# Prologue scheduling: order of the first up-projection weight splits on the Scalar and GpSimd queues, and the length of the PE warm-up runs

A Trainium2 kernel in raw Bass, reviewed for correctness before it was run.

## The reference

~~~python
import jax, jax.numpy as jnp
from jax import lax
import numpy as np
D_MODEL = 1024
BATCH = 1
SEQ = 2048
DEPTH = 1
DEC_BATCH = 1
DEC_SEQ = 512
PAST_LEN = 128
N_MIXERS = 4
D_FF = 4 * D_MODEL
EPS = 1e-6
POOL_WINDOWS = (2, 4, 8, 16)
N_POOL_GROUPS = len(POOL_WINDOWS)
POOL_GROUP = D_MODEL // N_POOL_GROUPS
CONV_WIDTH = 31
SGU_WIDTH = D_MODEL
SGU_HEADS = 4
SGU_HEAD_DIM = SGU_WIDTH // SGU_HEADS
SGU_CHUNK = 128
FNET_GROUPS = 4
FNET_GROUP = D_MODEL // FNET_GROUPS
N_POOL_LAYERS = (DEPTH - 0 + N_MIXERS - 1) // N_MIXERS
N_CONV_LAYERS = (DEPTH - 1 + N_MIXERS - 1) // N_MIXERS
N_SGU_LAYERS = (DEPTH - 2 + N_MIXERS - 1) // N_MIXERS
N_FNET_LAYERS = (DEPTH - 3 + N_MIXERS - 1) // N_MIXERS
kernel_name = "interleaved_pool_conv_sgu_fourier_encoder"
def rms_norm(x, g):
    xf = x.astype(jnp.float32)
    y = xf * lax.rsqrt(jnp.mean(xf * xf, axis=-1, keepdims=True) + EPS)
    return (y * g.astype(jnp.float32)).astype(x.dtype)
def layer_norm(x, g, b):
    xf = x.astype(jnp.float32)
    mu = jnp.mean(xf, axis=-1, keepdims=True)
    xc = xf - mu
    var = jnp.mean(xc * xc, axis=-1, keepdims=True)
    y = xc * lax.rsqrt(var + EPS) * g.astype(jnp.float32) + b.astype(jnp.float32)
    return y.astype(x.dtype)
def pool_mixer(h, w, scale):
    B, S, D = h.shape
    hf = h.astype(jnp.float32)
    cs = jnp.concatenate([jnp.zeros((B, 1, D), jnp.float32), jnp.cumsum(hf, axis=1)], axis=1)
    t = jnp.arange(S)
    outs = []
    for g, win in enumerate(POOL_WINDOWS):
        lo = jnp.maximum(t - win // 2, 0)
        hi = jnp.minimum(t + win // 2, S)
        sl = slice(g * POOL_GROUP, (g + 1) * POOL_GROUP)
        csg = cs[:, :, sl]
        cnt = (hi - lo).astype(jnp.float32)[None, :, None]
        mean = (jnp.take(csg, hi, axis=1) - jnp.take(csg, lo, axis=1)) / cnt
        outs.append(mean - hf[:, :, sl])
    d = jnp.stack(outs, axis=2).astype(h.dtype)
    y = jnp.einsum('bsgc,gce->bsge', d, w).reshape(B, S, D)
    return y * scale
def conv_mixer(h, w_in, b_in, dw, dw_b, ln_g, ln_b, w_out, b_out):
    a = jnp.einsum('bsd,de->bse', h, w_in) + b_in
    val, gate = jnp.split(a, 2, axis=-1)
    g = val * jax.nn.sigmoid(gate)
    pad = CONV_WIDTH // 2
    c = lax.conv_general_dilated(
        g, dw[:, None, :], window_strides=(1,), padding=[(pad, pad)],
        dimension_numbers=('NWC', 'WIO', 'NWC'), feature_group_count=D_MODEL) + dw_b
    c = jax.nn.silu(layer_norm(c, ln_g, ln_b))
    return jnp.einsum('bsd,de->bse', c, w_out) + b_out
def sgu_mixer(h, w_in, b_in, ln_g, ln_b, ws, bs, w_out, b_out):
    B, S, _ = h.shape
    z = jax.nn.gelu(jnp.einsum('bsd,de->bse', h, w_in) + b_in)
    u, v = jnp.split(z, 2, axis=-1)
    v = layer_norm(v, ln_g, ln_b)
    v = v.reshape(B, S // SGU_CHUNK, SGU_CHUNK, SGU_HEADS, SGU_HEAD_DIM)
    v = jnp.einsum('hqp,bcphd->bcqhd', ws, v) + bs.T[:, :, None]
    y = u * v.reshape(B, S, SGU_WIDTH)
    return jnp.einsum('bse,ed->bsd', y, w_out) + b_out
def fourier_mixer(h, w_out, b_out):
    B, S, D = h.shape
    hg = h.astype(jnp.float32).reshape(B, S, FNET_GROUPS, FNET_GROUP)
    f = jnp.fft.fftn(hg, axes=(1, 3), norm='ortho').real.astype(h.dtype).reshape(B, S, D)
    return jnp.einsum('bsd,de->bse', f, w_out) + b_out
def sqrelu_mlp(h, w_up, w_down):
    a = jax.nn.relu(jnp.einsum('bsd,df->bsf', h, w_up))
    return jnp.einsum('bsf,fd->bsd', a * a, w_down)
def trunk(x, norm_mix_g, norm_mlp_g, w_up, w_down, final_norm_g,
          pool_w, pool_scale,
          conv_w_in, conv_b_in, conv_dw, conv_dw_b, conv_ln_g, conv_ln_b, conv_w_out, conv_b_out,
          sgu_w_in, sgu_b_in, sgu_ln_g, sgu_ln_b, sgu_ws, sgu_bs, sgu_w_out, sgu_b_out,
          fnet_w_out, fnet_b_out):
    for i in range(DEPTH):
        m, j = i % N_MIXERS, i // N_MIXERS
        h = rms_norm(x, norm_mix_g[i])
        if m == 0:
            y = pool_mixer(h, pool_w[j], pool_scale[j])
        elif m == 1:
            y = conv_mixer(h, conv_w_in[j], conv_b_in[j], conv_dw[j], conv_dw_b[j],
                           conv_ln_g[j], conv_ln_b[j], conv_w_out[j], conv_b_out[j])
        elif m == 2:
            y = sgu_mixer(h, sgu_w_in[j], sgu_b_in[j], sgu_ln_g[j], sgu_ln_b[j],
                          sgu_ws[j], sgu_bs[j], sgu_w_out[j], sgu_b_out[j])
        else:
            y = fourier_mixer(h, fnet_w_out[j], fnet_b_out[j])
        x = x + y
        x = x + sqrelu_mlp(rms_norm(x, norm_mlp_g[i]), w_up[i], w_down[i])
    return rms_norm(x, final_norm_g)
def setup_inputs(seed: int = 0) -> dict:
    key = jax.random.key(seed)
    ks = jax.random.split(key, 32)
    D = D_MODEL
    def nrm(k, shape, scale):
        return jax.random.normal(k, shape, jnp.float32) * scale
    def gain(k, shape):
        return 1.0 + 0.05 * jax.random.normal(k, shape, jnp.float32)
    return {
        "x_prompt": nrm(ks[0], (BATCH, SEQ, D), 1.0),
        "x_sample": nrm(ks[1], (DEC_BATCH, DEC_SEQ, D), 1.0),
        "norm_mix_g": gain(ks[2], (DEPTH, D)),
        "norm_mlp_g": gain(ks[3], (DEPTH, D)),
        "w_up": nrm(ks[4], (DEPTH, D, D_FF), D ** -0.5),
        "w_down": nrm(ks[5], (DEPTH, D_FF, D), D_FF ** -0.5),
        "final_norm_g": gain(ks[6], (D,)),
        "pool_w": nrm(ks[7], (N_POOL_LAYERS, N_POOL_GROUPS, POOL_GROUP, POOL_GROUP), POOL_GROUP ** -0.5),
        "pool_scale": gain(ks[8], (N_POOL_LAYERS, D)),
        "conv_w_in": nrm(ks[9], (N_CONV_LAYERS, D, 2 * D), D ** -0.5),
        "conv_b_in": nrm(ks[10], (N_CONV_LAYERS, 2 * D), 0.02),
        "conv_dw": nrm(ks[11], (N_CONV_LAYERS, CONV_WIDTH, D), CONV_WIDTH ** -0.5),
        "conv_dw_b": nrm(ks[12], (N_CONV_LAYERS, D), 0.02),
        "conv_ln_g": gain(ks[13], (N_CONV_LAYERS, D)),
        "conv_ln_b": nrm(ks[14], (N_CONV_LAYERS, D), 0.02),
        "conv_w_out": nrm(ks[15], (N_CONV_LAYERS, D, D), D ** -0.5),
        "conv_b_out": nrm(ks[16], (N_CONV_LAYERS, D), 0.02),
        "sgu_w_in": nrm(ks[17], (N_SGU_LAYERS, D, 2 * SGU_WIDTH), D ** -0.5),
        "sgu_b_in": nrm(ks[18], (N_SGU_LAYERS, 2 * SGU_WIDTH), 0.02),
        "sgu_ln_g": gain(ks[19], (N_SGU_LAYERS, SGU_WIDTH)),
        "sgu_ln_b": nrm(ks[20], (N_SGU_LAYERS, SGU_WIDTH), 0.02),
        "sgu_ws": nrm(ks[21], (N_SGU_LAYERS, SGU_HEADS, SGU_CHUNK, SGU_CHUNK), SGU_CHUNK ** -0.5),
        "sgu_bs": gain(ks[22], (N_SGU_LAYERS, SGU_HEADS, SGU_CHUNK)),
        "sgu_w_out": nrm(ks[23], (N_SGU_LAYERS, SGU_WIDTH, D), SGU_WIDTH ** -0.5),
        "sgu_b_out": nrm(ks[24], (N_SGU_LAYERS, D), 0.02),
        "fnet_w_out": nrm(ks[25], (N_FNET_LAYERS, D, D), D ** -0.5),
        "fnet_b_out": nrm(ks[26], (N_FNET_LAYERS, D), 0.02),
    }
def reference(x_prompt, x_sample, norm_mix_g, norm_mlp_g, w_up, w_down, final_norm_g,
              pool_w, pool_scale,
              conv_w_in, conv_b_in, conv_dw, conv_dw_b, conv_ln_g, conv_ln_b, conv_w_out, conv_b_out,
              sgu_w_in, sgu_b_in, sgu_ln_g, sgu_ln_b, sgu_ws, sgu_bs, sgu_w_out, sgu_b_out,
              fnet_w_out, fnet_b_out):
    params = (norm_mix_g, norm_mlp_g, w_up, w_down, final_norm_g,
              pool_w, pool_scale,
              conv_w_in, conv_b_in, conv_dw, conv_dw_b, conv_ln_g, conv_ln_b, conv_w_out, conv_b_out,
              sgu_w_in, sgu_b_in, sgu_ln_g, sgu_ln_b, sgu_ws, sgu_bs, sgu_w_out, sgu_b_out,
              fnet_w_out, fnet_b_out)
    y_prompt = trunk(x_prompt, *params)
    y_sample = trunk(x_sample, *params)
    return (y_prompt, y_sample)
_drawn_inputs = setup_inputs
def setup_inputs(seed=0):
    import zlib
    import numpy as np
    out = dict(_drawn_inputs(seed))
    spreads = {}
    factors = {}
    for name, (base, spread) in spreads.items():
        noise = np.random.default_rng([zlib.crc32(name.encode()), seed]).standard_normal(out[name].shape)
        drawn = base * np.exp(spread * noise) if base else spread * noise
        out[name] = __import__('jax').numpy.asarray(drawn.astype(out[name].dtype))
    for name, factor in factors.items():
        out[name] = (out[name] * factor).astype(out[name].dtype)
    return out
~~~

## The kernel before

This version passed the check below.

Parts that the change does not touch are left out, as marked.

~~~python
from contextlib import ExitStack
import concourse.bass as bass
from concourse import mybir
from concourse.alu_op_type import AluOpType as ALU
P = 128
D = 1024
F = 4096
GT = 512
GROUPS = 5
EPS = 1e-6
WINDOWS = 4
WC = D // WINDOWS
CT = WC // P
HALO = 8
HT = GT + 2 * HALO
NORMS = GT // P + 1
FC = 256
CHUNKS = F // FC
FT = FC // P
DT = D // P
TT = GT // P
HALF = 512
NH = D // HALF
OUTS = TT * NH
RING = 4
MIX_PAIRS = WINDOWS
PAIRS = CHUNKS // 2
PAIR_OUTS = 2 * OUTS
MIX_PAIR_OUTS = PAIR_OUTS + TT
GROUP_OUTS = PAIRS * PAIR_OUTS + WINDOWS * TT
ACC_LOADS = 16
FIRST_OUTS = WINDOWS * TT
TURNS = CT + 1
INNER = P - 2 * HALO
CUTS = [P - HALO + i * INNER for i in range(TT)]
OUT_AT = [0] + CUTS
OUT_N = [b - a for a, b in zip(OUT_AT, CUTS + [GT])]
ROW_AT = [0] + [c - HALO for c in CUTS]
ROW_N = [min(P, GT + HALO - at) for at in ROW_AT]
TILES = len(OUT_AT)
BAND = OUT_N[0]
TILE_ORDER = (0, 1, 4, 2, 3)
ACT_TILES = (0, 1, 4)
DVE_TILES = (2, 3)
LAST = GROUPS - 1
SLOTS = D // WC
WARM_UP = (16, 16)
FIRST = 0
SUM_STEPS = [sum(v + 2 for v in range(w)) for w in range(WINDOWS + 1)]
def build(nc, x, halos, w_up, w_down, pool_w, pool_scale, g_mix, g_mlp, g_fin, ends, bands, ident_in,
          out):
    f32 = mybir.dt.float32
    f32r = mybir.dt.float32r
    ACT = mybir.ActivationFunctionType
    ds = bass.ds
    pool_w_v = pool_w.rearrange("g (t p) e -> p (g t) e", p=P)
    ctx = ExitStack()
    with ctx:
        def sb(name, shape, dt=f32):
            return ctx.enter_context(nc.sbuf_tensor(name, shape, dt))
        def pb(name, shape):
            return ctx.enter_context(nc.psum_tensor(name, shape, f32))
        def sem(name):
            return ctx.enter_context(nc.semaphore(name))
        with ExitStack() as rooms:
            def room(name, shape):
                return rooms.enter_context(nc.sbuf_tensor(name, shape, f32))
            first_x = room("first_x", [P, TILES, D])
            band = room("band", [P, 2, WINDOWS, BAND])
            band_x = room("band_x", [P, TILES, WINDOWS, BAND])
        h2_hi = sb("h2_hi", [P, DT, GT], f32r)
        h2_lo = sb("h2_lo", [P, DT, GT], f32r)
        wd_hi = sb("wd_hi", [P, FT, D], f32r)
        wd_lo = sb("wd_lo", [P, FT, D], f32r)
        wu_raw = sb("wu_raw", [P, FT, DT, P])
        wu_hi = sb("wu_hi", [P, FT, DT, P], f32r)
        wu_lo = sb("wu_lo", [P, FT, DT, P], f32r)
        wd_raw = sb("wd_raw", [P, FT, D])
        relu = sb("relu", [P, FT, GT])
        square = sb("square", [P, FT, GT])
        a_hi = sb("a_hi", [P, 2, FT, GT], f32r)
        a_lo = sb("a_lo", [P, 2, FT, GT], f32r)
        wd_last_hi = h2_hi[:, 0:FT * NH, :]
        wd_last_lo = h2_lo[:, 0:FT * NH, :]
        acc = sb("acc", [P, TT, D])
        xr = sb("xr", [P, TT, D])
        xh = sb("xh", [2 * HALO, D])
        xw = sb("xw", [P, NORMS, WC])
        ht = sb("ht", [P, CT, HT])
        sums = [sb(f"sums{i}", [P, CT, HT]) for i in range(2)]
        end_scale = sb("end_scale", [P, WINDOWS, CT, 2, HALO])
        dt_hi = sb("dt_hi", [P, CT, GT], f32r)
        dt_lo = sb("dt_lo", [P, CT, GT], f32r)
        junk = dt_hi[:, :, :].rearrange("p c t -> p (c t)")
        x1 = sb("x1", [P, TT, D])
        pw_hi = sb("pw_hi", [P, WINDOWS * CT, WC], f32r)
        pw_lo = sb("pw_lo", [P, WINDOWS * CT, WC], f32r)
        g_fin_b = sb("g_fin_b", [P, D])
        g_mix_c = sb("g_mix_c", [P, DT])
        g_mlp_c = sb("g_mlp_c", [P, DT])
        ident = sb("ident", [P, P])
        power = sb("power", [P, NORMS])
        eps = sb("eps", [P, NORMS])
        warm = sb("warm", [P, 1])
        warm_square = sb("warm_square", [P, 1])
        ms_x = sb("ms_x", [P, NORMS])
        me_x = sb("me_x", [P, NORMS])
        rs_x = sb("rs_x", [P, NORMS])
        ms_m = sb("ms_m", [P, TT])
        ms_part = sb("ms_part", [P, WINDOWS, TT])
        me_m = sb("me_m", [P, TT])
        rs_m = sb("rs_m", [P, TT])
        ms_f = sb("ms_f", [P, TT])
        ms_end = sb("ms_end", [P, 1])
        me_end = sb("me_end", [P, 1])
        me_f = sb("me_f", [P, TT])
        rs_f = sb("rs_f", [P, TT])
        pw_raw = acc[:, 0:2, :].rearrange("p a (b e) -> p (a b) e", e=WC)
        scale_b = acc[:, 2, :]
        row_squares = [x1[:, i, :] for i in range(TT)] + [junk]
        first_squares = square[:, :, :].rearrange("p c t -> p (c t)")
        wd_room = [wd_lo[:, t, :].rearrange("p (c t) -> p c t", c=CT) for t in range(FT)]
        first_dt = [(dt_hi[:, :, :], dt_lo[:, :, :]), wd_room,
                    (a_hi[:, 0, :, :], a_hi[:, 1, :, :]), (a_lo[:, 0, :, :], a_lo[:, 1, :, :])]
        up_ps = pb("up_ps", [P, FT, HALF])
        ring_ps = pb("ring_ps", [P, RING, HALF])
        mix_ps = pb("mix_ps", [P, 2, HALF])
        first_banks = [mix_ps[:, :, :], up_ps[:, :, :], ring_ps[:, 0:2, :], ring_ps[:, 2:4, :]]
        def first_out_bank(w, j):
            if w == 0:
                return (mix_ps if j < 2 else up_ps)[:, j % 2, :]
            return ring_ps[:, j, :]
        def h2_bank(m, d):
            if m is FIRST and d % 6 > 1:
                return ring_ps[:, d % 6 - 2, :]
            return mix_ps[:, d % (6 if m is FIRST else 2), :]
        acc_moved = sem("acc_moved")
# ... lines 138 to 196 left out
        LAST_BASE = ring_base(GROUPS - 1)
        MIX_END = MIX_PAIRS * MIX_PAIR_OUTS
        def window_sums(engine, eng, w, ht, room, done_sem, done):
            src = ht
            for level in range(w + 1):
                shift = 2 ** level
                last = level == w
                first = HALO - 2 ** w
                n = GT + 2 ** (w + 1) - 2 * shift
                dst, to = room[level % 2], (2 ** w if last else 0)
                engine.tensor_tensor(dst[:, :, first + to:first + to + n], src[:, :, first:first + n],
                                     src[:, :, first + shift:first + shift + n], ALU.add).then_inc(done_sem, 1)
                done = done + 1
                eng.wait_ge(done_sem, done)
# ... lines 211 to 215 left out
        def _(sp):
# ... lines 217 to 293 left out
            with sp.Fori(0, GROUPS - 2) as g:
                group(g, True, True)
            group(GROUPS - 2, True, False)
            group(LAST, False, False)
            sp.wait_ge(acc_moved, ACC_LOADS + 16 * (TT * GROUPS + NH - 1))
        @block.scalar
        def _(act):
            def split_wu(n, t, first=False):
                act.wait_ge(wu_in[t], 16 * (n + 1))
                if not first:
                    act.wait_ge(up_done, FT * (n - 1) + t + 1)
                nc.scalar.copy(wu_hi[:, t, :, :], wu_raw[:, t, :, :]).then_inc(wu_hi_done, 1)
            def split_wd(n, outs_before):
                for t in range(FT):
                    act.wait_ge(wd_in, 16 * (n + 1))
                    act.wait_ge(ring_full, outs_before)
                    nc.scalar.copy(wd_hi[:, t, :], wd_raw[:, t, :]).then_inc(wd_hi_done, 1)
            def activate(n, slot, t, first=False):
                act.wait_ge(up_done, FT * n + t + 1)
                if not first:
                    act.wait_ge(square_done, FT * (n - 1) + t + 1)
                nc.scalar.activation(relu[:, t, :], up_ps[:, t, :], ACT.Relu).then_inc(relu_done, 1)
                act.wait_ge(relu_done, FT * n + t + 1)
                nc.scalar.activation(a_hi[:, slot, t, :], relu[:, t, :], ACT.Square).then_inc(a_hi_done, 1)
            def follow_up(n, slot, first=False):
                for t in range(FT):
                    activate(n, slot, t, first)
                    split_wu(n + 1, t)
            def mean_square(src, dst, rows=P, squares=junk):
                return nc.scalar.activation(squares[0:rows, :], src, ACT.Square, scale=D ** -0.5, accum_out=dst)
            def row_stats(m):
                for j in range(NORMS):
                    act.wait_ge(*((xr_in[j], 16 * (m + 1)) if j < TT else (halo_in, 16 * m)))
                    if j > 0:
                        act.wait_ge(ms_x_done, NORMS * (m - 1) + j)
                    rows, src = (P, xr[:, j, :]) if j < TT else (2 * HALO, xh[:, :])
                    mean_square(src, ms_x[0:rows, j:j + 1], rows).then_inc(ms_x_done, 1)
            def norm_rows(m, w):
                act.wait_ge(rs_x_done, m)
                for j in range(NORMS):
                    rows, src = (P, xr[:, j, ds(w * WC, WC)]) if j < TT else (2 * HALO, xh[:, ds(w * WC, WC)])
                    nc.scalar.activation(xw[0:rows, j, :], src, ACT.Copy,
                                         scale=rs_x[0:rows, j:j + 1]).then_inc(xw_done, 1)
            def keep_turned(m, w):
                v = WINDOWS * (m - 1) + w
                for c in range(CT):
                    act.wait_ge(x_turned, TURNS * v + c + 1)
                    nc.scalar.copy(ht[:, c, HALO:HALO + GT], mix_ps[:, c, :]).then_inc(ht_done, 1)
                act.wait_ge(x_turned, TURNS * v + TURNS)
                both = ht[:, :, :].rearrange("p c (a b) -> p c a b", b=HALO)[:, :, 0:HT // HALO:HT // HALO - 1, :]
                src = mix_ps[:, 0, 0:CT * P].rearrange("p (c a b) -> p c a b", c=CT, b=HALO)[:, :, 0:2, :]
                nc.scalar.copy(both, src).then_inc(ht_done, 1)
            def split_pooled(m, w):
                act.wait_ge(diff_done, WINDOWS * (m - 1) + w + 1)
                nc.scalar.copy(dt_hi[:, :, :], sums[w % 2][:, :, HALO:HALO + GT]).then_inc(dt_hi_done, 1)
            def mixed_stats(m, outs):
                act.wait_ge(ring_read, outs)
                for j in range(TT):
                    if j > 0:
                        act.wait_ge(ms_m_done, TT * (m - 1) + j)
                    mean_square(x1[:, j, :], ms_m[:, j:j + 1]).then_inc(ms_m_done, 1)
            def norm_mixed(m):
                act.wait_ge(rs_m_done, m + 1)
                for j in range(TT):
                    nc.scalar.activation(xr[:, j, :], x1[:, j, :], ACT.Copy,
                                         scale=rs_m[:, j:j + 1]).then_inc(x1n_done, 1)
            def split_h2(m, d):
                act.wait_ge(transposed, DT * m + d + 1)
                nc.scalar.activation(h2_hi[:, d, :], h2_bank(m, d), ACT.Copy,
                                     scale=g_mlp_c[:, d:d + 1]).then_inc(h2_hi_done, 1)
            def final_stats(g, outs_before):
                for j in range(TT if g is not LAST else TT - 1):
                    act.wait_ge(ring_read, outs_before + NH * (j + 1))
                    if j > 0:
                        act.wait_ge(ms_f_done, TT * g + j)
                    mean_square(acc[:, j, :], ms_f[:, j:j + 1]).then_inc(ms_f_done, 1)
                if g is LAST:
                    j = TT - 1
                    for h, dst in ((0, ms_f[:, j:j + 1]), (1, ms_end[:, :])):
                        act.wait_ge(ring_read, outs_before + NH * j + h + 1)
                        act.wait_ge(ms_f_done, TT * g + j + h)
                        mean_square(acc[:, j, h * HALF:(h + 1) * HALF], dst,
                                    squares=junk[:, h * HALF:(h + 1) * HALF]).then_inc(ms_f_done, 1)
            act.wait_ge(const_set, 3)
            mean_square(eps[:, 0:1], warm[:, :], squares=warm_square)
            for i in ACT_TILES:
                act.wait_ge(first_in[i], 16)
                n = ROW_N[i]
                mean_square(first_x[0:n, i, :], ms_x[0:n, i:i + 1], n, row_squares[i]).then_inc(first_ms_done[i], 1)
            def first_split(w):
                act.wait_ge(banded, CT * (w + 1))
                nc.scalar.copy(first_dt[w][0], first_banks[w]).then_inc(first_hi_done, 1)
            def first_mixed_stats(i):
                for j in range(TT):
                    n = TT * i + j
                    slot, c = n % SLOTS, slice(i * WC, (i + 1) * WC)
                    act.wait_ge(ring_read, n + 1)
                    if n >= SLOTS:
                        act.wait_ge(ms_part_done, n + 1 - SLOTS)
                    mean_square(x1[:, j, c], ms_part[:, i, j:j + 1],
                                squares=first_squares[:, slot * WC:(slot + 1) * WC]).then_inc(ms_part_done, 1)
            def split_pool_w(w):
                act.wait_ge(pool_scaled, CT * (w + 1))
                part = slice(w * CT, (w + 1) * CT)
                nc.scalar.copy(pw_hi[:, part, :], pw_raw[:, part, :]).then_inc(pool_hi, 1)
            act.wait_ge(band_in, 16)
            for i in (4, 2):
                act.wait_ge(first_rs_done, TILE_ORDER.index(i) + 1)
                n = ROW_N[i]
                nc.scalar.activation(band_x[0:n, i, :, 0:OUT_N[i]], band[0:n, 1, :, 0:OUT_N[i]], ACT.Copy,
                                     scale=rs_x[0:n, i:i + 1]).then_inc(band_scaled[i], 1)
            split_pool_w(0)
            first_split(0)
            first_split(1)
            split_pool_w(1)
            first_split(2)
            first_split(3)
            split_pool_w(2)
            split_pool_w(3)
            first_mixed_stats(0)
            split_wu(0, 0, first=True)
            split_wu(0, 1, first=True)
            for i in range(1, WINDOWS):
                first_mixed_stats(i)
            act.wait_ge(rs_m_done, 1)
            for h in range(NH):
                c = slice(h * HALF, (h + 1) * HALF)
                nc.scalar.activation(xr[:, 0, c], x1[:, 0, c], ACT.Copy,
                                     scale=rs_m[:, 0:1]).then_inc(first_x1n[h], 1)
            act.wait_ge(gain_in, 32)
            for d in range(DT):
                split_h2(FIRST, d)
            follow_up(0, 0, first=True)
            def pair(n, outs):
                split_wd(n - 1, outs)
                follow_up(n, 1)
                split_wd(n, outs + OUTS)
                follow_up(n + 1, 0)
            def mix_pair(g, w):
                n = CHUNKS * g + 2 * w + 1
                outs = ring_base(g) + w * MIX_PAIR_OUTS
                split_wd(n - 1, outs)
                if w == 0:
                    row_stats(g + 1)
                follow_up(n, 1)
                norm_rows(g + 1, w)
                if w > 0:
                    act.wait_ge(dt_lo_done, WINDOWS * g + w)
                keep_turned(g + 1, w)
                split_wd(n, outs + OUTS)
                follow_up(n + 1, 0)
                split_pooled(g + 1, w)
            with act.Fori(0, GROUPS - 1) as g:
                n0 = CHUNKS * g
                outs = ring_base(g)
                for w in range(MIX_PAIRS):
                    mix_pair(g, w)
                n = n0 + 2 * MIX_PAIRS + 1
                split_wd(n - 1, outs + MIX_END)
                follow_up(n, 1)
                mixed_stats(g + 1, outs + MIX_END)
                norm_mixed(g + 1)
                split_wd(n, outs + MIX_END + OUTS)
                follow_up(n + 1, 0)
                with act.Fori(1, PAIRS - 1 - MIX_PAIRS) as i:
                    pair(n0 + 2 * (i + MIX_PAIRS) + 1, outs + MIX_END + i * PAIR_OUTS)
                last = outs + GROUP_OUTS - PAIR_OUTS
                n = n0 + CHUNKS - 1
                split_wd(n - 1, last)
                activate(n, 1, 0)
                split_wu(n + 1, 0)
                activate(n, 1, 1)
                split_h2(g + 1, 0)
                split_h2(g + 1, 1)
                split_wu(n + 1, 1)
                for d in range(2, DT):
                    split_h2(g + 1, d)
                split_wd(n, last + OUTS)
                follow_up(n + 1, 0)
                final_stats(g, last + OUTS)
                act.wait_ge(ms_f_done, TT * (g + 1))
            n0 = CHUNKS * (GROUPS - 1)
            with act.Fori(0, PAIRS - 1) as i:
                pair(n0 + 2 * i + 1, LAST_BASE + i * PAIR_OUTS)
            last = LAST_BASE + (PAIRS - 1) * PAIR_OUTS
            split_wd(n0 + CHUNKS - 2, last)
            n = n0 + CHUNKS - 1
            for t in range(FT):
                activate(n, 1, t)
            for t in range(FT):
                act.wait_ge(wd_in, 16 * (n + 1))
                act.wait_ge(up_done, FT * (n + 1))
                nc.scalar.copy(wd_last_hi[:, NH * t:NH * (t + 1), :],
                               wd_raw[:, t, :].rearrange("p (h e) -> p h e", h=NH)).then_inc(wd_hi_done, 1)
            final_stats(LAST, last + OUTS)
        @block.vector
        def _(dve):
            def split_wu(n, t):
                dve.wait_ge(wu_hi_done, FT * n + t + 1)
                nc.vector.tensor_tensor(wu_lo[:, t, :, :], wu_raw[:, t, :, :], wu_hi[:, t, :, :].bitcast(f32),
                                        ALU.subtract).then_inc(wu_lo_done, 1)
            def split_wd(n):
                for t in range(FT):
                    dve.wait_ge(wd_hi_done, FT * n + t + 1)
                    nc.vector.tensor_tensor(wd_lo[:, t, :], wd_raw[:, t, :], wd_hi[:, t, :].bitcast(f32),
                                            ALU.subtract).then_inc(wd_lo_done, 1)
            def split_a(n, slot, t):
                dve.wait_ge(a_hi_done, FT * n + t + 1)
                dve.wait_ge(square_done, FT * n + t + 1)
                nc.vector.tensor_tensor(a_lo[:, slot, t, :], square[:, t, :], a_hi[:, slot, t, :].bitcast(f32),
                                        ALU.subtract).then_inc(a_lo_done, 1)
            def add_down(outs, o, base=acc):
                j, c = o // NH, slice((o % NH) * HALF, (o % NH + 1) * HALF)
                dve.wait_ge(ring_full, outs + o + 1)
                nc.vector.tensor_tensor(acc[:, j, c], ring_ps[:, o % RING, :], base[:, j, c],
# ... lines 509 to 580 left out
            for d in range(DT):
                split_h2(FIRST, d)
            split_wu(1, 0)
            split_wu(1, 1)
            def step(n, slot, outs, after={}, first_of=None):
                split_wd(n - 1)
                for t in range(FT):
                    split_a(n - 1, slot, t)
                split_wu(n + 1, 0)
                if first_of is not None:
                    dve.wait_ge(acc_moved, ACC_LOADS + 16 * TT * first_of)
                for o in range(OUTS):
                    add_down(outs, o, acc if first_of is None else x1)
                    if o == 0:
                        split_wu(n + 1, 1)
                    for work in after.get(o, []):
                        work()
# ... lines 598 to 607 left out
            with dve.Fori(0, GROUPS - 1) as g:
                n0 = CHUNKS * g
                outs = ring_base(g)
                for w in range(MIX_PAIRS):
                    mix_pair(g, w)
                with dve.Fori(MIX_PAIRS, PAIRS - 1) as i:
                    pair(n0 + 2 * i + 1, outs + WINDOWS * TT + i * PAIR_OUTS)
                n = n0 + CHUNKS - 1
                last = outs + GROUP_OUTS - PAIR_OUTS
                split_wd(n - 1)
                split_a(n - 1, 0, 0)
                split_a(n - 1, 0, 1)
                split_wu(n + 1, 0)
                split_h2(g + 1, 0)
                split_h2(g + 1, 1)
                for o in range(OUTS):
                    add_down(last, o)
                    if o == 0:
                        split_wu(n + 1, 1)
                    elif o + 1 < DT:
                        split_h2(g + 1, o + 1)
                step(n + 1, 1, last + OUTS,
                     {NH * (j + 2) - 1: [lambda j=j: finish(g, j)] for j in range(TT - 1)})
                finish(g, TT - 1)
            g = LAST
            n0 = CHUNKS * g
            pair(n0 + 1, LAST_BASE, first_of=g)
            with dve.Fori(1, PAIRS - 1) as i:
                pair(n0 + 2 * i + 1, LAST_BASE + i * PAIR_OUTS)
            n = n0 + CHUNKS - 1
            last = LAST_BASE + (PAIRS - 1) * PAIR_OUTS
            split_wd(n - 1)
            split_a(n - 1, 0, 0)
            split_a(n - 1, 0, 1)
            for o in range(OUTS):
                add_down(last, o)
                if 2 <= o < 2 + FT:
                    t = o - 2
                    split_a(n, 1, t)
                    dve.wait_ge(wd_hi_done, FT * n + t + 1)
                    nc.vector.tensor_tensor(wd_last_lo[:, NH * t:NH * (t + 1), :],
                                            wd_raw[:, t, :].rearrange("p (h e) -> p h e", h=NH),
                                            wd_last_hi[:, NH * t:NH * (t + 1), :].bitcast(f32),
                                            ALU.subtract).then_inc(wd_lo_done, 1)
            for o in range(OUTS):
                add_down(last + OUTS, o)
                if o % NH == NH - 1 and o >= 2 * NH - 1:
                    finish(g, o // NH - 1)
            for h in range(NH):
                c = slice(h * HALF, (h + 1) * HALF)
                dve.wait_ge(rs_f_done, TT * GROUPS)
                nc.vector.scalar_tensor_tensor(acc[:, TT - 1, c], acc[:, TT - 1, c], rs_f[:, TT - 1:TT],
                                               g_fin_b[:, c], ALU.mult, ALU.mult).then_inc(final_done, 1)
        @block.gpsimd
        def _(pool):
            def squares(n, first=False):
                for t in range(FT):
                    pool.wait_ge(relu_done, FT * n + t + 1)
                    if not first:
                        pool.wait_ge(a_lo_done, FT * (n - 1) + t + 1)
                    nc.gpsimd.tensor_tensor(square[:, t, :], relu[:, t, :], relu[:, t, :],
                                            ALU.mult).then_inc(square_done, 1)
            def rms(ms, me, rs, width, me_sem, count, rs_sem, add=None):
                nc.gpsimd.tensor_tensor(me, ms, eps[:, 0:width] if add is None else add, ALU.add).then_inc(me_sem, 1)
                pool.wait_ge(me_sem, count)
                nc.gpsimd.tensor_tensor(rs, me, power[:, 0:width], ALU.pow).then_inc(rs_sem, 1)
            def row_rms(m):
                pool.wait_ge(ms_x_done, NORMS * m)
                rms(ms_x[:, :], me_x[:, :], rs_x[:, :], NORMS, me_x_done, m, rs_x_done)
            def mixed_rms(m):
                pool.wait_ge(ms_m_done, TT * m)
                rms(ms_m[:, :], me_m[:, :], rs_m[:, :], TT, me_m_done, WINDOWS + m, rs_m_done)
            def final_rms(g):
                for j in range(TT if g is not LAST else TT - 1):
                    c = slice(j, j + 1)
                    pool.wait_ge(ms_f_done, TT * g + j + 1)
                    rms(ms_f[:, c], me_f[:, c], rs_f[:, c], 1, me_f_done, TT * g + j + 1, rs_f_done)
            def next_sums(m, w):
                pool.wait_ge(ends_in, 16 * m)
                pool.wait_ge(ht_done, TURNS * (WINDOWS * (m - 1) + w + 1))
                window_sums(nc.gpsimd, pool, w, ht, sums, summed,
                            SUM_STEPS[WINDOWS] * (m - 1) + SUM_STEPS[w])
            pool.wait_ge(const_set, 3)
            for k, i in enumerate(TILE_ORDER):
                c = slice(i, i + 1)
                pool.wait_ge(first_ms_done[i], 1)
                rms(ms_x[:, c], me_x[:, c], rs_x[:, c], 1, first_me_done, k + 1, first_rs_done)
            for w in range(WINDOWS):
                part = slice(w * CT, (w + 1) * CT)
                pool.wait_ge(pool_hi, w + 1)
                nc.gpsimd.tensor_tensor(pw_lo[:, part, :], pw_raw[:, part, :], pw_hi[:, part, :].bitcast(f32),
                                        ALU.subtract).then_inc(pool_lo, 1)
            for t in range(FT):
                pool.wait_ge(wu_hi_done, t + 1)
                nc.gpsimd.tensor_tensor(wu_lo[:, t, :, :], wu_raw[:, t, :, :], wu_hi[:, t, :, :].bitcast(f32),
                                        ALU.subtract).then_inc(wu_lo_done, 1)
            for i in range(WINDOWS):
                pool.wait_ge(ms_part_done, TT * (i + 1))
                if i > 0:
                    pool.wait_ge(me_m_done, i)
                nc.gpsimd.tensor_tensor(me_m[:, :], ms_part[:, i, :], me_m[:, :] if i > 0 else eps[:, 0:TT],
                                        ALU.add).then_inc(me_m_done, 1)
            pool.wait_ge(me_m_done, WINDOWS)
            nc.gpsimd.tensor_tensor(rs_m[:, :], me_m[:, :], power[:, 0:TT], ALU.pow).then_inc(rs_m_done, 1)
            squares(0, first=True)
            with pool.Fori(0, GROUPS - 1) as g:
                n0 = CHUNKS * g
                row_rms(g + 1)
                for w in range(MIX_PAIRS):
                    squares(n0 + 2 * w + 1)
                    next_sums(g + 1, w)
                    squares(n0 + 2 * w + 2)
                squares(n0 + 2 * MIX_PAIRS + 1)
                mixed_rms(g + 1)
                with pool.Fori(2 * MIX_PAIRS + 1, CHUNKS) as i:
                    squares(n0 + i + 1)
                final_rms(g)
            n0 = CHUNKS * (GROUPS - 1)
            with pool.Fori(1, CHUNKS) as i:
                squares(n0 + i)
            final_rms(LAST)
            c = slice(TT - 1, TT)
            pool.wait_ge(ms_f_done, TT * GROUPS)
            nc.gpsimd.tensor_tensor(me_end[:, :], ms_f[:, c], eps[:, 0:1], ALU.add).then_inc(me_f_done, 1)
            pool.wait_ge(me_f_done, TT * GROUPS)
            pool.wait_ge(ms_f_done, TT * GROUPS + 1)
            rms(me_end[:, :], me_f[:, c], rs_f[:, c], 1, me_f_done, TT * GROUPS + 1, rs_f_done, ms_end[:, :])
        @block.tensor
        def _(pe):
            def up_tile(n, t, each=lambda d: None):
                pe.wait_ge(wu_lo_done, FT * n + t + 1)
                for d in range(DT):
                    each(d)
                    o = up_ps[:, t, :]
                    nc.tensor.matmul(o, wu_hi[:, t, d, :], h2_hi[:, d, :], start=(d == 0), stop=False)
                    nc.tensor.matmul(o, wu_hi[:, t, d, :], h2_lo[:, d, :], start=False, stop=False)
                    last = nc.tensor.matmul(o, wu_lo[:, t, d, :], h2_hi[:, d, :], start=False, stop=(d == DT - 1))
                last.then_inc(up_done, 1)
            def up(n, each=lambda d: None):
                for t in range(FT):
                    pe.wait_ge(relu_done, FT * (n - 1) + t + 1)
                    up_tile(n, t, each if t == 0 else lambda d: None)
            def down_out(slot, outs, o, final=False):
                j, h = o // NH, o % NH
                r = slice(j * P, (j + 1) * P)
                c = slice(h * HALF, (h + 1) * HALF)
                pe.wait_ge(ring_read, outs + o + 1 - RING)
                dst = ring_ps[:, o % RING, :]
                for t in range(FT):
                    hi, lo = wd_hi[:, t, c], wd_lo[:, t, c]
                    if final:
                        hi, lo = wd_last_hi[:, NH * t + h, :], wd_last_lo[:, NH * t + h, :]
                    nc.tensor.matmul(dst, a_hi[:, slot, t, r], hi, start=(t == 0), stop=False)
                    nc.tensor.matmul(dst, a_hi[:, slot, t, r], lo, start=False, stop=False)
                    last = nc.tensor.matmul(dst, a_lo[:, slot, t, r], hi, start=False, stop=(t == FT - 1))
                last.then_inc(ring_full, 1)
            def down_ready(n):
                pe.wait_ge(wd_lo_done, FT * (n + 1))
                pe.wait_ge(a_lo_done, FT * (n + 1))
            def down(n, slot, outs, final=False, after={}):
                down_ready(n)
                for o in range(OUTS):
                    down_out(slot, outs, o, final)
                    for work in after.get(o, []):
                        work()
            def turn_window(m, w):
                v = WINDOWS * (m - 1) + w
                pe.wait_ge(xw_done, NORMS * (v + 1))
                for c in range(CT):
                    for j in range(TT):
                        last = nc.tensor.transpose(mix_ps[:, c, j * P:(j + 1) * P],
                                                   xw[:, j, c * P:(c + 1) * P], ident[:, :])
                    last.then_inc(x_turned, 1)
            def turn_halos(m, w):
                pe.wait_ge(ht_done, TURNS * (WINDOWS * (m - 1) + w) + 1)
                for c in range(CT):
                    last = nc.tensor.transpose(mix_ps[:, 0, c * P:(c + 1) * P],
                                               xw[:, TT, c * P:(c + 1) * P], ident[:, :])
                last.then_inc(x_turned, 1)
            def pool_tile(w, j, dst, hi=dt_hi, lo=dt_lo):
                r = slice(j * P, (j + 1) * P)
                for c in range(CT):
                    q = w * CT + c
                    nc.tensor.matmul(dst, hi[:, c, r], pw_hi[:, q, :], start=(c == 0), stop=False)
                    nc.tensor.matmul(dst, hi[:, c, r], pw_lo[:, q, :], start=False, stop=False)
                    last = nc.tensor.matmul(dst, lo[:, c, r], pw_hi[:, q, :], start=False, stop=(c == CT - 1))
                last.then_inc(ring_full, 1)
            def pool_out(m, w, outs):
                pe.wait_ge(dt_lo_done, WINDOWS * (m - 1) + w + 1)
                for j in range(TT):
                    pe.wait_ge(ring_read, outs + j + 1 - RING)
                    pool_tile(w, j, ring_ps[:, j, 0:WC])
            def transpose(m, d):
                if m is FIRST:
                    if d >= 6:
# ... lines 803 to 812 left out
            def keep_clock(count):
                for _ in range(count):
                    nc.tensor.transpose(ring_ps[:, 3, 0:P], ident[:, :], ident[:, :])
            keep_clock(WARM_UP[0])
            for i in TILE_ORDER:
                n = ROW_N[i]
                pe.wait_ge(band_scaled[i], 1)
                for w in range(WINDOWS):
                    for c in range(CT):
                        ch = slice(w * WC + c * P, w * WC + (c + 1) * P)
                        last = nc.tensor.matmul(first_banks[w][:, c, OUT_AT[i]:OUT_AT[i] + OUT_N[i]],
                                                first_x[0:n, i, ch], band_x[0:n, i, w, 0:OUT_N[i]],
                                                start=True, stop=True)
                        if i == TILE_ORDER[-1]:
                            last.then_inc(banded, 1)
# ... lines 828 to 835 left out
            pe.wait_ge(ring_read, FIRST_OUTS)
            keep_clock(WARM_UP[1])
            def first_transpose(d):
                pe.wait_ge(first_x1n[d // (DT // NH)], TT)
# ... lines 840 to 896 left out
            down(n - 1, 0, last)
            down(n, 1, last + OUTS, final=True)
def end_scales():
    import numpy as np
# ... lines 901 to 922 left out
def kernel(x_prompt, x_sample, norm_mix_g, norm_mlp_g, w_up, w_down, final_norm_g, pool_w, pool_scale, **unused):
# ... lines 924 to 948 left out
    args = [nc.dram_tensor(name, a.shape, mybir.dt.float32, kind="ExternalInput").ap() for name, a in arrays.items()]
    out = nc.dram_tensor("out", (GROUPS, GT, D), mybir.dt.float32, kind="ExternalOutput").ap()
# ... lines 951 to 956 left out
~~~

## The change

The change shortens the path from the first group's pooled rows to its second norm. The hi/lo split of the second weight tile of chunk 0 moves behind the mean-square work on ACT, and behind the `rs_m` power on GpSimd, so that `rs_m_done` fires sooner. PE needs that tile only after the first up tile, so its split can overlap the normalising and the transposes. The two `keep_clock` runs grow to 20 and 26 transposes to keep PE busy up to its next real work.

~~~diff
--- before.py
+++ after.py
@@ -43,9 +43,9 @@
 ACT_TILES = (0, 1, 4)
 DVE_TILES = (2, 3)
 LAST = GROUPS - 1
 SLOTS = D // WC
-WARM_UP = (16, 16)
+WARM_UP = (20, 26)
 FIRST = 0
 SUM_STEPS = [sum(v + 2 for v in range(w)) for w in range(WINDOWS + 1)]
 def build(nc, x, halos, w_up, w_down, pool_w, pool_scale, g_mix, g_mlp, g_fin, ends, bands, ident_in,
           out):
@@ -411,11 +411,11 @@
             split_pool_w(2)
             split_pool_w(3)
             first_mixed_stats(0)
             split_wu(0, 0, first=True)
-            split_wu(0, 1, first=True)
             for i in range(1, WINDOWS):
                 first_mixed_stats(i)
+            split_wu(0, 1, first=True)
             act.wait_ge(rs_m_done, 1)
             for h in range(NH):
                 c = slice(h * HALF, (h + 1) * HALF)
                 nc.scalar.activation(xr[:, 0, c], x1[:, 0, c], ACT.Copy,
@@ -696,20 +696,22 @@
                 part = slice(w * CT, (w + 1) * CT)
                 pool.wait_ge(pool_hi, w + 1)
                 nc.gpsimd.tensor_tensor(pw_lo[:, part, :], pw_raw[:, part, :], pw_hi[:, part, :].bitcast(f32),
                                         ALU.subtract).then_inc(pool_lo, 1)
-            for t in range(FT):
+            def split_first_wu(t):
                 pool.wait_ge(wu_hi_done, t + 1)
                 nc.gpsimd.tensor_tensor(wu_lo[:, t, :, :], wu_raw[:, t, :, :], wu_hi[:, t, :, :].bitcast(f32),
                                         ALU.subtract).then_inc(wu_lo_done, 1)
+            split_first_wu(0)
             for i in range(WINDOWS):
                 pool.wait_ge(ms_part_done, TT * (i + 1))
                 if i > 0:
                     pool.wait_ge(me_m_done, i)
                 nc.gpsimd.tensor_tensor(me_m[:, :], ms_part[:, i, :], me_m[:, :] if i > 0 else eps[:, 0:TT],
                                         ALU.add).then_inc(me_m_done, 1)
             pool.wait_ge(me_m_done, WINDOWS)
             nc.gpsimd.tensor_tensor(rs_m[:, :], me_m[:, :], power[:, 0:TT], ALU.pow).then_inc(rs_m_done, 1)
+            split_first_wu(1)
             squares(0, first=True)
             with pool.Fori(0, GROUPS - 1) as g:
                 n0 = CHUNKS * g
                 row_rms(g + 1)
~~~

## The check

The check is the build for the chip, then a run in the instruction-level simulator with its race detector on. The run must end, and the outputs must be finite and agree with the reference within bounds. The ways it can end:

A. it passes
B. a data race: two accesses to the same memory (SBUF, PSUM or DRAM) that nothing orders, a PSUM bank conflict among them
C. a semaphore race: a wait that different increments can meet, or an increment or clear that is not ordered with a wait and can change what the wait sees
D. deadlock or hang: instructions wait on each other for ever, whether the build finds the cycle, the simulator stops, or the run times out
E. NaN or inf turns up in an output or on the way
F. wrong values: finite, but they differ from the reference by more than the check allows
G. a read of memory that was never written or still holds another tile's data, or an access out of bounds
H. the build refuses the kernel: no space, an operand or instruction that the hardware rules do not allow, or a check of the builder such as low-precision accumulation
I. the chip stops the program with an error

## The review, before the run

**Warm-up runs.** `keep_clock` writes only `ring_ps[:, 3, 0:P]`. The second run follows `pe.wait_ge(ring_read, FIRST_OUTS)`, so the pooled outputs have already been read. Later writers of that bank (`first_banks[3]`, `h2_bank`) are also on PE. Neither count enters a semaphore value. Safe.

**ACT order.** `wu_hi_done` still rises for (0,0), (0,1), (1,0), all from ACT, so its counts keep their meaning. `split_wu(0, 1, first=True)` needs only `wu_in[1]`. The three `first_mixed_stats` now ahead of it need `ring_read`, which comes from earlier pool outputs. Safe.

**Deadlock.** GpSimd now computes `me_m` and `rs_m` before waiting for `wu_hi_done >= 2`. ACT raises that count before it waits for `rs_m_done`. The `ms_part_done` increments also come before both. There is no cycle in the visible code. An SP prologue that waited for the second low half before loading an input of the pooled rows would make one, but such a load order is unlikely.

**Buffers.** `wu_raw`, `wu_hi` and `wu_lo` lie past the `rooms` overlay: about 34 KB of rooms against 40 KB of `h2_hi`, `h2_lo` and `wd_hi`. `first_squares` lives in `square`, whose first GpSimd write still follows all the statistics. Shapes, dtypes and arithmetic are unchanged.

**`wu_lo_done`, the place that deserves least trust.** Two engines increment it. GpSimd makes increments 1 and 2 for chunk 0, and DVE makes all later ones, starting with `split_wu(1, 0)`. Consumers treat the count as a tile number: PE's `up_tile` waits for `FT * n + t + 1`, so 1 for tile (0,0) and 2 for tile (0,1). That holds only if GpSimd's second increment always precedes DVE's first.

Before the change it did. GpSimd issued both splits ahead of the `rs_m` power. DVE's first split hung from `rs_m_done` through the ACT normalisation, the PE transposes, `h2`, up tile (0,0), `up_done >= 1`, ACT `split_wu(1, 0)` and `wu_hi_done >= 3`. GpSimd's program order put increment 2 before `rs_m_done`, and so before that whole chain.

Now `split_first_wu(1)` comes after the instruction that increments `rs_m_done`. The chain to DVE can proceed without it:

- `up_tile(0, 0)` needs `wu_lo_done >= 1` only.
- In `follow_up(0, 0, first=True)`, `activate` skips the `square_done` wait. ACT's `split_wu(1, 0)` then needs `up_done >= 1` and the reload of `wu_raw[:, 0]`.
- DVE `split_wu(1, 0)` needs `wu_hi_done >= 3` and increments `wu_lo_done`.

With GpSimd held between `rs_m` and its second split, the count goes 1 (GpSimd), then 2 (DVE). PE's wait for 2 before `up_tile(0, 1)` would pass with `wu_lo[:, 1]` unwritten. An SP wait for the same value before reloading `wu_raw[:, 1]` would have the same flaw.

In actual timing GpSimd should win. Its split is 1024 elements per partition, about 2.2 µs at the 2.6 cycles per element the Trainium skill's GPSIMD page gives for two inputs. The other path has normalisation, transposes and 24 matmuls of 512 columns. Values should therefore come out right, but the order rests on duration alone, and a race detector does not accept that.

Two hidden places could close the gap. PE's first chunk might wait for `wu_lo_done >= FT` before its first `up_done`. SP might wait for both low halves before reloading tile 0. The per-tile wait in `up_tile`, the per-tile `wu_in[t]` and the purpose of the move all point to sequential per-tile waits.

**Other counts.** `relu_done`, `square_done`, `me_m_done`, `rs_m_done` and `up_done` keep their totals. The loops begin with the same `wu_lo_done` total, after which DVE is its only producer.

Chances: A 0.30, B 0.05, C 0.59, D 0.03, E 0.005, F 0.01, G 0.005, H 0.005, I 0.005.

Forecast: C

## The result

The version failed with a semaphore race.

~~~text
SemaphoreRace: DVE (I-1463) increments semaphore 111:wu_lo_done from 2 to 3 and is not ordered after SP (I-79)'s wait for it >= 2, which can be met by Pool (I-2638) (incremented it to 2) and also by this update: on hardware the wait may pass after either.
~~~

## The repair

A later version passed the same check. Against the failing version:

~~~diff
--- before.py
+++ after.py
@@ -574,18 +574,19 @@
             for h in range(NH):
                 c = slice(h * HALF, (h + 1) * HALF)
                 for j in range(1, TT):
                     dve.wait_ge(rs_m_done, 1)
                     nc.vector.tensor_scalar(xr[:, j, c], x1[:, j, c], rs_m[:, j:j + 1], None,
                                             ALU.mult).then_inc(first_x1n[h], 1)
             dve.wait_ge(gain_in, 32)
             for d in range(DT):
                 split_h2(FIRST, d)
+            dve.wait_ge(wu_lo_done, FT)
             split_wu(1, 0)
             split_wu(1, 1)
             def step(n, slot, outs, after={}, first_of=None):
                 split_wd(n - 1)
                 for t in range(FT):
                     split_a(n - 1, slot, t)
                 split_wu(n + 1, 0)
                 if first_of is not None:
                     dve.wait_ge(acc_moved, ACC_LOADS + 16 * TT * first_of)
~~~

## Why

**The lines at fault.** The GpSimd part of the change makes the fault. `split_first_wu(0)` stays ahead of the `me_m` sums, but `split_first_wu(1)` now follows the power that raises `rs_m_done`.

`wu_lo_done` has two producers. GpSimd makes the first two increments, for the two weight tiles of chunk 0. DVE makes the rest, starting with `split_wu(1, 0)`. Readers use the count as a tile number, so "2" is meant to say that `wu_lo[:, 1]` of chunk 0 is done and its `wu_raw` has been read.

**Before the change.** GpSimd issued both low splits and then the `rs_m` power. The context lines of the repair show that DVE runs `dve.wait_ge(rs_m_done, 1)` in its own queue before it reaches `split_wu(1, 0)`. So increment 2 preceded `rs_m_done`, which preceded DVE's first increment. Nothing but GpSimd could bring the count to 2.

**After the change.** `rs_m_done` no longer covers increment 2, and the remaining path to DVE does not need it:

1. GpSimd raises `wu_lo_done` to 1, then raises `rs_m_done`.
2. ACT and DVE normalise, PE transposes, and `up_tile(0, 0)` runs with a wait for `wu_lo_done >= 1`.
3. ACT's `activate` for that tile needs `up_done >= 1`. With `first=True` it skips `square_done`, so GpSimd's later `squares(0, first=True)` gives no ordering either.
4. ACT's `split_wu(1, 0)` raises `wu_hi_done` to 3, and DVE's `split_wu(1, 0)` increments `wu_lo_done`.

None of these steps waits for `split_first_wu(1)`. The value 2 can therefore come from GpSimd's second increment or from DVE's first. In the simulated run GpSimd was first: Pool incremented it to 2 and DVE went from 2 to 3. The checker rejects the wait because the other order is allowed. The waiter it names is SP, at I-79.

The message also rules out two possible rescues in the code left out. Had PE needed a count of 2 before its first `up_done`, GpSimd's increment would have been ordered before DVE's. Had SP's wait for 2 preceded its reload of tile 0, DVE's update would have been ordered after that wait.

**The repair.** One line, `dve.wait_ge(wu_lo_done, FT)`, stands before DVE's `split_wu(1, 0)`. `FT` is 256 // 128 = 2. DVE has not yet incremented the semaphore there, so only GpSimd's two increments can meet this wait. DVE's first increment then always takes the count from 2 to 3. This is a real cure, since the wait holds DVE back whatever the timing. It adds no cycle: GpSimd's second split needs `wu_hi_done >= 2`, which ACT raises before it waits for `rs_m_done`.

The rest of the change is innocent. The repair is that single line, so the new `WARM_UP`, the move of ACT's `split_wu(0, 1, first=True)` and the move on GpSimd all remain in a version that passes.

**Not settled.** SP's lines are left out, so what its wait protects is not shown; a reload of `wu_raw[:, 1]` fits. PE's `up_tile(0, 1)` also waits for 2 and, by its shown line, is exposed to the same ambiguity. One report was printed, and it does not name PE. Undoing only the GpSimd move should also restore the order (not run).

## On a chip

It could do harm: the overview page of the Trainium skill says engines run in parallel and synchronise only through semaphores, so if GpSimd were late, DVE's increment could supply the 2, and by the code PE could read `wu_lo[:, 1]` before it is written. The simulated run had GpSimd first, and the path to DVE looks much longer than one split, so wrong data seems unlikely. No chip run is shown.

## The review in hindsight

The review was right. The deciding step was to list the producers of `wu_lo_done`, note that "Two engines increment it", and ask what kept GpSimd's second increment ahead of DVE's first. It found that the old order came from GpSimd's program order ahead of `rs_m_done`, and that `split_first_wu(1)` had moved past that point. It then walked the path to DVE and found no other wait in the printed code. It also kept apart likely timing, which favours GpSimd, and guaranteed order.

Two small differences remain. It put PE's wait first, with SP's as a second possibility, and the tool named SP's. It also traced the old order through ACT, PE and `up_done`, while the repair's context shows a shorter edge, DVE's own `dve.wait_ge(rs_m_done, 1)`. Those DVE and SP lines were left out, and neither point alters the cause. The two hidden rescues it allowed for are both excluded by the tool's message.

## What to carry to other kernels

When an instruction that increments a semaphore moves within its queue, find out whether another engine increments the same semaphore, and what ordered the two producers before the move. The order may have hung on a different semaphore that the moved instruction used to precede, as `rs_m_done` did here. Where a count stands for a tile number, check that some edge puts the first producer's last increment before the second producer's first; in this repair it is the second producer's wait for the first one's final count. A long path on the other side is not an order.
